# A change to a kernel

A Trainium2 kernel in Tile. Each change is traced through the code before it is run; then its result is given, and at the end why.

## The inputs

From the reference program:

~~~python
D_MODEL = 1024
BATCH = 1
SEQ = 512
DEPTH = 1
HEAD_DIM = 64
RMS_EPS = 1e-6
NEG_INF = -1e30
ATTN_SCALE = HEAD_DIM ** -0.5
POOL_WIDTH = 512
POOL_GROUPS = 4
POOL_GROUP_DIM = POOL_WIDTH // POOL_GROUPS
POOL_WINDOWS = (2, 4, 8, 16)
SWA_Q_HEADS = 8
SWA_KV_HEADS = 2
SWA_GROUP = SWA_Q_HEADS // SWA_KV_HEADS
SWA_WINDOW = 128
SWA_BLOCK = 128
SWA_WIDTH = SWA_Q_HEADS * HEAD_DIM
SWA_KV_WIDTH = SWA_KV_HEADS * HEAD_DIM
MOBA_HEADS = 8
MOBA_BLOCK = 256
MOBA_TOPK = 3
MOBA_Q_CHUNK = 64
MOBA_WIDTH = MOBA_HEADS * HEAD_DIM
N_BRANCH = 3
IN_SIZES = (POOL_WIDTH, POOL_WIDTH,
            SWA_WIDTH, SWA_KV_WIDTH, SWA_KV_WIDTH, SWA_WIDTH,
            MOBA_WIDTH, MOBA_WIDTH, MOBA_WIDTH, MOBA_WIDTH,
            N_BRANCH * D_MODEL)
IN_WIDTH = sum(IN_SIZES)
kernel_name = "hybrid_pool_swa_moba_gated_merge"
_drawn_inputs = setup_inputs
def setup_inputs(seed: int = 0) -> dict:
    key = jax.random.key(seed)
    ks = jax.random.split(key, 11)
    nrm = jax.random.normal
    x = nrm(ks[0], (BATCH, SEQ, D_MODEL), jnp.float32)
    norm_g = 1.0 + 0.05 * nrm(ks[1], (DEPTH, D_MODEL), jnp.float32)
    w_in = nrm(ks[2], (DEPTH, D_MODEL, IN_WIDTH), jnp.float32) * D_MODEL ** -0.5
    pool_w = nrm(ks[3], (DEPTH, POOL_GROUPS, POOL_GROUP_DIM, POOL_GROUP_DIM), jnp.float32) * POOL_GROUP_DIM ** -0.5
    pool_scale = 1.0 + 0.1 * nrm(ks[4], (DEPTH, POOL_WIDTH), jnp.float32)
    sink_logits = 0.5 * nrm(ks[5], (DEPTH, SWA_Q_HEADS), jnp.float32)
    w_proj_a = nrm(ks[6], (DEPTH, POOL_WIDTH, D_MODEL), jnp.float32) * POOL_WIDTH ** -0.5
    w_proj_b = nrm(ks[7], (DEPTH, SWA_WIDTH, D_MODEL), jnp.float32) * SWA_WIDTH ** -0.5
    w_proj_c = nrm(ks[8], (DEPTH, MOBA_WIDTH, D_MODEL), jnp.float32) * MOBA_WIDTH ** -0.5
    w_out = nrm(ks[9], (DEPTH, D_MODEL, D_MODEL), jnp.float32) * D_MODEL ** -0.5
    final_norm_g = 1.0 + 0.05 * nrm(ks[10], (D_MODEL,), jnp.float32)
    return {"x": x, "norm_g": norm_g, "w_in": w_in, "pool_w": pool_w, "pool_scale": pool_scale,
            "sink_logits": sink_logits, "w_proj_a": w_proj_a, "w_proj_b": w_proj_b,
            "w_proj_c": w_proj_c, "w_out": w_out, "final_norm_g": final_norm_g}
def setup_inputs(seed=0):
    import zlib
    import numpy as np
    out = dict(_drawn_inputs(seed))
    spreads = {}
    factors = {'sink_logits': 26.121}
    for name, (base, spread) in spreads.items():
        noise = np.random.default_rng([zlib.crc32(name.encode()), seed]).standard_normal(out[name].shape)
        drawn = base * np.exp(spread * noise) if base else spread * noise
        out[name] = __import__('jax').numpy.asarray(drawn.astype(out[name].dtype))
    for name, factor in factors.items():
        out[name] = (out[name] * factor).astype(out[name].dtype)
    return out
~~~

## The kernel

This version passes the check below.

~~~python
from contextlib import ExitStack
import concourse.bass as bass
import concourse.tile as tile
from concourse import mybir
from concourse._compat import with_exitstack
from concourse.masks import make_identity
F32 = mybir.dt.float32
F32R = mybir.dt.float32r
I32 = mybir.dt.int32
AF = mybir.ActivationFunctionType
OP = mybir.AluOpType
P = 128
D = 1024
S = 512
KT = D // P
NT = S // P
HD = 64
NEG = -1e30
BIG = 3e38
EPS = 1e-6
SCALE = HD ** -0.5
WINDOWS = (2, 4, 8, 16)
WIDTHS = (("ax", 512), ("az", 512), ("bq", 512), ("bk", 128), ("bv", 128), ("bz", 512),
          ("cq", 512), ("ck", 512), ("cv", 512), ("cz", 512), ("ga", D), ("gb", D), ("gc", D))
UNITS = ([("cq", i) for i in range(4)] + [("ck", 0), ("ck", 1)] + [("cv", i) for i in range(4)]
         + [("ck", 2), ("ck", 3), ("bk", 0), ("bv", 0)] + [(n, i) for n in ("bq", "ax") for i in range(4)])
PAIRS = [(n, p) for n in ("az", "bz", "cz") for p in range(2)]
LEAD = 2
EARLY = 10
START, STEP = 57, 13
ON_SCALAR = (range(4,12))
SCORE, NORM = (0, 1, 6, 6), 10
TURN_C, TURN_B = (15, 17, 21), (18, 21)
WEIGH = (27, 29)
VTURN, MIX = 12, 22
TAIL = 3
ORDER = (0, 4, 1, 5, 2, 6, 3, 7)
AFTER = 283
SUMS = (118,128,138,148)
def weight_blocks():
    names = list(UNITS) + [(n, 2 * p + f) for n, p in PAIRS for f in range(2)]
    for kind in ("ga", "gb", "gc", "pab", "pc", "wo"):
        names += [(kind, j) for j in range(KT)]
    return [(name, 512 if name[0] == "pc" else 1024) for name in names]
def weight_items():
    def seven(n, p, between=()):
        a, s13, s24, d = (((n, x, p), c) for x, c in (("A", 1024), ("S13", 1024), ("S24", 1024), ("D", 512)))
        return [a, s13, *between, s24, d]
    items = [(u, 1024) for u in UNITS]
    for n, p in PAIRS:
        items += seven(n, p)
    order = [(n, p) for n in "abc" for p in range(4)]
    proj = [(("p" + n, p), 1024) for n, p in order]
    for m, (n, p) in enumerate(order):
        items += seven("g" + n, p, proj[m - LEAD:m - LEAD + 1] if m >= LEAD else ())
    return items + proj[len(proj) - LEAD:] + [(("wo", j), 1024) for j in range(KT)]
@with_exitstack
def trunk(ctx: ExitStack, tc: tile.TileContext, a, out: bass.AP):
    nc = tc.nc
    pool = ctx.enter_context(tc.tile_pool(name="sb", bufs=1))
    psum = ctx.enter_context(tc.tile_pool(name="ps", bufs=2, space=bass.MemoryType.PSUM))
    dram = ctx.enter_context(tc.tile_pool(name="dr", bufs=1, space=bass.MemoryType.DRAM))
    def const(name, shape, dt=F32):
        return pool.tile(shape, dt, name=name, tag=name, bufs=1)
    def t2(dt, name):
        return pool.tile([P, S], dt, name=name, tag="t2", bufs=4)
    def unit(dt, name, shape=(2, S)):
        return pool.tile([P, *shape], dt, name=name, tag="u", bufs=32)
    def halves(dt, name):
        u = unit(dt, name)
        return u[:, 0, :], u[:, 1, :]
    def bank(tag, name):
        return psum.tile([P, 512], F32, name=name, tag=tag, bufs=2)
    row = {name: n for n, (name, _) in enumerate(weight_blocks())}
    items = weight_items()
    index = {name: n for n, (name, _) in enumerate(items)}
    raw_w, w_hi, w_lo = {}, {}, {}
    done = {"load": 0, "split": 0}
    def raw_tile(n):
        raw_w[n] = pool.tile([P, 1024], F32, name=f"wr{n}", tag="wr", bufs=5)
        return raw_w[n]
    def load(m):
        (kind, *part, i), cols = items[m]
        if part == ["S24"]:
            return
        t = raw_tile(m)
        if kind in ("pa", "pb", "pc"):
            r = row["pc" if kind == "pc" else "pab", 2 * i]
            c = slice(512, 1024) if kind == "pb" else slice(0, 512)
            nc.sync.dma_start(t.rearrange("p (b c) -> p b c", b=2),
                              a["w"][r:r + 2, :, c].rearrange("b p c -> p b c"))
            return
        if not part:
            nc.sync.dma_start(t[:, :cols], a["w"][row[kind, i]][:, :cols])
            return
        f1 = row[kind, 2 * i]
        if part == ["A"]:
            nc.sync.dma_start(t, a["w"][f1])
        elif part == ["D"]:
            nc.sync.dma_start(t[:, :512], a["w"][f1 + 1][:, 512:])
        else:
            nc.sync.dma_start(t.rearrange("p (b c) -> p b c", b=2),
                              a["w"][f1:f1 + 2, :, :512].rearrange("b p c -> p b c"))
            nc.gpsimd.dma_start(t, a["w"][f1 + 1], accum_op=OP.add)
    def load_upto(n):
        while done["load"] <= min(n, len(items) - 1):
            load(done["load"])
            done["load"] += 1
    def parts_of(n):
        w_hi[n] = pool.tile([P, 1024], F32R, name=f"wh{n}", tag="wh", bufs=4)
        w_lo[n] = pool.tile([P, 1024], F32R, name=f"wl{n}", tag="wl", bufs=4)
    def split_cols(n, c):
        nc.scalar.copy(w_hi[n][:, c], raw_w[n][:, c])
        (nc.gpsimd if 4 <= n < 8 else nc.vector).tensor_sub(w_lo[n][:, c], raw_w[n][:, c], w_hi[n][:, c].bitcast(F32))
    def split_upto(n):
        while done["split"] <= min(n, len(items) - 1):
            m = done["split"]
            load_upto(m)
            if "S24" in items[m][0]:
                kind, _, p = items[m][0]
                a_, s13 = (index[kind, x, p] for x in ("A", "S13"))
                raw_w[m], s13 = raw_w[a_], raw_w[s13]
                one_, two_ = slice(0, 512), slice(512, 1024)
                nc.vector.tensor_add(raw_w[m][:, one_], raw_w[m][:, one_], s13[:, two_])
                nc.vector.tensor_add(raw_w[m][:, two_], raw_w[m][:, two_], raw_w[m][:, one_])
            parts_of(m)
            split_cols(m, slice(0, items[m][1]))
            done["split"] += 1
            load_upto(m + 4)
    def weights(name, ahead=3):
        n = index[name]
        split_upto(n + ahead)
        return w_hi[n], w_lo[n]
    def split(src, name):
        hi, lo = halves(F32R, name)
        nc.scalar.copy(hi, src)
        nc.vector.tensor_sub(lo, src, hi.bitcast(F32))
        return hi, lo
    def mm3(ps, lh, ll, rh, rl, start, stop, more=False):
        nc.tensor.matmul(ps, lh, rh, start=start, stop=False, skip_group_check=more)
        nc.tensor.matmul(ps, lh, rl, start=False, stop=False, skip_group_check=more)
        nc.tensor.matmul(ps, ll, rh, start=False, stop=stop, skip_group_check=more)
    opening = ctx.enter_context(ExitStack())
    opening.enter_context(tc.manual_schedule())
    one = const("one", [P, 1])
    nc.vector.memset(one, 1.0)
    nc.scalar.sqrt(one, one)
    zero = const("zero", [P, P])
    nc.vector.memset(zero, 0.0)
    warm = bank("T", "ps_warm")
    for n in range(2):
        nc.tensor.matmul(warm, zero, zero[:, 0:1].to_broadcast([P, 512]), start=True, stop=True)
    g_sb = const("g_sb", [P, KT])
    nc.scalar.dma_start(g_sb, a["norm_g"])
    xT = [h for k in range(0, KT, 2) for h in halves(F32, f"xT{k}")]
    for n in range(2):
        raw_tile(n)
    for k in range(KT):
        nc.sync.dma_start(xT[k], a["xT"][:, k, :])
        if k % 2 == 0:
            c = slice(k * P, (k + 2) * P)
            for n in range(2):
                nc.sync.dma_start(raw_w[n][:, c], a["w"][n][:, c])
    done["load"] = 2
    load_upto(3)
    xn = [unit(F32, f"xn{t}", (D,)) for t in range(NT)]
    for t in range(NT):
        nc.sync.dma_start(xn[t], a["x"][t * P:(t + 1) * P, :])
    sink_sb = const("sink_sb", [P, 8])
    nc.gpsimd.dma_start(sink_sb, bass.AP(tensor=a["sink"].tensor, offset=a["sink"].offset, ap=[[0, P], [1, 8]]))
    psc_sb = const("psc_sb", [P, 4])
    nc.gpsimd.dma_start(psc_sb, a["pool_scale"])
    ident = const("ident", [P, P])
    make_identity(nc, ident)
    mask_c = const("mask_c", [P, 512])
    nc.gpsimd.memset(mask_c, 0.0)
    nc.gpsimd.affine_select(out=mask_c[:, 384:], in_=mask_c[:, 384:], compare_op=OP.is_ge, fill=NEG,
                            base=0, pattern=[[-1, P]], channel_multiplier=1)
    mask_s = const("mask_s", [P, 256])
    nc.gpsimd.memset(mask_s, 0.0)
    nc.gpsimd.affine_select(out=mask_s[:, :P], in_=mask_s[:, :P], compare_op=OP.is_gt, fill=NEG,
                            base=0, pattern=[[1, P]], channel_multiplier=-1)
    nc.gpsimd.affine_select(out=mask_s[:, P:], in_=mask_s[:, P:], compare_op=OP.is_ge, fill=NEG,
                            base=0, pattern=[[-1, P]], channel_multiplier=1)
    count = const("count", [P, 16], I32)
    nc.gpsimd.iota(count, pattern=[[1, 16]], base=1, channel_multiplier=0)
    inv_count = const("inv_count", [P, 16])
    nsink = const("nsink", [P, 8])
    xg = []
    for n in range(2):
        parts_of(n)
    first = [bank("big", f"acc{n}") for n in range(2)]
    for k in range(KT):
        hi, lo = halves(F32R, f"xg{k}")
        nc.scalar.activation(hi, xT[k], AF.Copy, scale=g_sb[:, k:k + 1])
        nc.vector.scalar_tensor_tensor(lo, xT[k], g_sb[:, k:k + 1], hi.bitcast(F32),
                                       op0=OP.mult, op1=OP.subtract)
        xg.append((hi, lo))
        if k % 2 == 0:
            for n in range(2):
                split_cols(n, slice(k * P, (k + 2) * P))
        for n in range(2):
            c = slice(k * P, (k + 1) * P)
            mm3(first[n], w_hi[n][:, c], w_lo[n][:, c], hi, lo, k == 0, k == KT - 1)
    nc.vector.tensor_copy(inv_count, count)
    nc.vector.reciprocal(inv_count, inv_count)
    nc.vector.tensor_scalar_mul(nsink, sink_sb, -1.0)
    done["split"] = 2
    small = const("small", [P, 32])
    rstd = const("rstd", [P, NT])
    nscale = const("nscale", [P, NT])
    rstd_bc = const("rstd_bc", [P, S])
    hT, hpair = {}, {}
    def square(t):
        junk = pool.tile([P, 1280], F32, name=f"junk{t}", tag="p", bufs=2)
        nc.scalar.activation(junk[:, :D], xn[t], AF.Square, accum_out=small[:, t:t + 1])
    def norm_rows():
        nc.vector.tensor_scalar(small[:, 4:8], small[:, 0:4], 0.25 / D, 0.25 * EPS, op0=OP.mult, op1=OP.add)
        v, y, z = small[:, 4:8], small[:, 8:12], small[:, 12:16]
        nc.scalar.sqrt(y, v)
        nc.vector.reciprocal(z, y)
        nc.vector.tensor_mul(z, z, v)
        nc.vector.tensor_add(z, z, y)
        nc.vector.reciprocal(rstd, z)
        nc.vector.tensor_scalar_mul(nscale, rstd, -SCALE)
    def norm_bcast():
        ps = bank("T", "ps_bc")
        for t in range(NT):
            nc.tensor.transpose(ps[:, t * P:(t + 1) * P], rstd[:, t:t + 1].to_broadcast([P, P]), ident)
        nc.scalar.copy(rstd_bc, ps)
    def normed(k):
        tmp = t2(F32, f"ht{k}")
        nc.vector.scalar_tensor_tensor(tmp, xT[k], g_sb[:, k:k + 1], rstd_bc, op0=OP.mult, op1=OP.mult)
        i, x = k % 4, k // 4
        if x == 0:
            hpair[i] = unit(F32R, f"hh{i}"), unit(F32R, f"hl{i}")
        hi, lo = (u[:, x, :] for u in hpair[i])
        nc.scalar.copy(hi, tmp)
        hT[k] = hi, lo, tmp
    def normed_rest(k):
        hi, lo, tmp = hT[k]
        nc.vector.tensor_sub(lo, tmp, hi.bitcast(F32))
        hT[k] = hi, lo
    parts, full, both, away = {}, {}, {}, {}
    pw = []
    vt = {}
    def aside(kind, p):
        if (kind, p) not in away:
            away[kind, p] = dram.tile([P, 2, S], F32, name=f"dr{kind}{p}", tag=f"dr{kind}{p}")
        return away[kind, p]
    def back(kind):
        for p in range(2):
            both[kind, p] = unit(F32, f"{kind}{p}")
            nc.sync.dma_start(both[kind, p], away[kind, p])
    def evacuate(u, ps):
        kind, i = u
        if kind == "ck" and UNITS.index(u) < EARLY:
            scaled = t2(F32, f"{kind}{i}s")
            nc.vector.tensor_mul(scaled, ps, rstd_bc)
            ps = scaled
        if kind in ("cq", "ck", "bq", "bk"):
            hi, lo = split(ps, f"{kind}{i}")
            top, low = slice(0, HD), slice(HD, P)
            if kind[1] == "q":
                two = parts[u] = unit(F32R, f"{kind}{i}two")
                moves = ((two, top, 0, hi, top), (two, low, 0, lo, top),
                         (two, low, 1, hi, low), (two, top, 1, lo, low))
            else:
                his, los = parts[u] = unit(F32R, f"{kind}{i}his"), unit(F32R, f"{kind}{i}los")
                moves = [(two, to, side, src, of) for two, src in ((his, hi), (los, lo))
                         for to, side, of in ((top, 0, top), (low, 0, top), (low, 1, low), (top, 1, low))]
            for two, to, side, src, of in moves:
                nc.sync.dma_start(two[to, side, :].bitcast(F32), src[of, :].bitcast(F32))
        else:
            full[u] = t2(F32, f"{kind}{i}")
            nc.scalar.copy(full[u], ps)
            if kind == "ax":
                pool_windows(i)
    def keep_v(t, ps):
        p3 = ps.rearrange("p (h d) -> p h d", h=8)
        vt[t] = unit(F32R, f"v{t}", (8, 2, HD))
        hi, lo = vt[t][:, :, 0, :], vt[t][:, :, 1, :]
        nc.scalar.activation(hi, p3, AF.Copy, scale=rstd[:, t:t + 1])
        nc.vector.scalar_tensor_tensor(lo, p3, rstd[:, t:t + 1], hi.bitcast(F32), op0=OP.mult, op1=OP.subtract)
    def turn_v(u):
        src = full.pop(u)
        ps = bank("T", "ps_v8")
        for t in range(NT):
            nc.tensor.transpose(ps[:, t * P:(t + 1) * P], src[:, t * P:(t + 1) * P], ident)
        p4 = ps.rearrange("p (t h d) -> p t h d", t=NT, h=2)
        vt["b"] = unit(F32R, "vb", (NT, 2, 2, HD))
        for n in range(2):
            hi, lo = vt["b"][:, :, n, 0, :], vt["b"][:, :, n, 1, :]
            nc.scalar.copy(hi, p4[:, :, n, :])
            nc.vector.tensor_sub(lo, p4[:, :, n, :], hi.bitcast(F32))
    def pool_windows(i):
        w = WINDOWS[i]
        x = full.pop(("ax", i))
        cur, n = x, 1
        while n < w:
            nxt = t2(F32, f"xs{i}_{n}")
            nc.gpsimd.tensor_copy(nxt[:, :n], cur[:, :n])
            nc.vector.tensor_add(nxt[:, n:], cur[:, n:], cur[:, :S - n])
            cur, n = nxt, 2 * n
        pooled = t2(F32, f"pooled{i}")
        nc.vector.scalar_tensor_tensor(pooled, cur, 1.0 / w, x, op0=OP.mult, op1=OP.subtract)
        e = w - 1
        nc.vector.tensor_mul(pooled[:, :e], cur[:, :e], inv_count[:, :e])
        nc.vector.tensor_sub(pooled[:, :e], pooled[:, :e], x[:, :e])
        parts["pooled", i] = split(pooled, f"po{i}")
    def pool_weights():
        pw_raw = t2(F32, "pw_raw")
        nc.gpsimd.dma_start(pw_raw, a["pool_w"])
        pw.extend(split(pw_raw, "pw"))
    def pool_mix(i):
        ps = bank("PV", f"ps_mix{i}")
        c = slice(i * P, (i + 1) * P)
        mm3(ps, pw[0][:, c], pw[1][:, c], *parts["pooled", i], True, True)
        o = t2(F32, f"oa{i}")
        nc.scalar.activation(o, ps, AF.Copy, scale=psc_sb[:, i:i + 1])
        nc.sync.dma_start(aside("oa", i // 2)[:, i % 2, :], o)
    heads, exps = {}, []
    class Head:
        pass
    def head(s):
        if s not in heads:
            h = heads[s] = Head()
            h.moba = s < 8
            n = s if h.moba else s - 8
            h.block, h.par = divmod(n, 2)
            h.rows = slice(h.par * HD, (h.par + 1) * HD)
            h.sink = h.block + 4 * h.par
            h.v = (lambda j: vt[j][:, n, :, :]) if h.moba else (lambda j: vt["b"][:, j, h.par, :, :])
            h.q = parts["cq" if h.moba else "bq", h.block]
            h.k = parts[("ck", h.block) if h.moba else ("bk", 0)]
            h.p = pool.tile([P, 1280], F32, name=f"p{s}", tag="p", bufs=2)
            h.st = pool.tile([P, 16], F32, name=f"st{s}", tag="st", bufs=4)
            h.pt, h.o = {}, None
        return heads[s]
    def place(h, i):
        if h.moba:
            return 64 * i * (i + 1), (i + 1) * P, 0
        return 256 * i, P if i == 0 else 256, max(0, i - 1) * P
    def score(s, i):
        h = head(s)
        at, n, k0 = place(h, i)
        wide = max(n, 192)
        ps = bank("S", f"ps_s{s}_{i}")
        qc, kc = slice(i * P, (i + 1) * P), slice(k0, k0 + wide)
        nc.tensor.matmul(ps[:, :wide], h.q[:, h.par, qc], h.k[0][:, h.par, kc], start=True, stop=False)
        nc.tensor.matmul(ps[:, :wide], h.q[:, h.par, qc], h.k[1][:, h.par, kc], start=False, stop=True)
        dst = h.p[:, at:at + n]
        if h.moba:
            mask, scale, least = mask_c[:, 512 - n:], nscale[:, i:i + 1], BIG
        else:
            mask, scale, least = mask_s[:, 256 - n:], -SCALE, nsink[:, h.sink:h.sink + 1]
        nc.vector.tensor_tensor_reduce(out=dst, in0=ps[:, :n], in1=mask, scale=scale, scalar=least,
                                       op0=OP.add, op1=OP.min, accum_out=h.st[:, i:i + 1])
        exps.append(nc.scalar.activation(dst, dst, AF.Exp, bias=h.st[:, i:i + 1], scale=-1.0,
                                         accum_out=h.st[:, 4 + i:5 + i]))
        if i == NT - 1 and not h.moba:
            exps[-1] = nc.scalar.activation(h.st[:, 8:12], h.st[:, 0:4], AF.Exp, bias=sink_sb[:, h.sink:h.sink + 1])
    def normalise(s):
        h = head(s)
        if not h.moba:
            nc.vector.tensor_add(h.st[:, 4:8], h.st[:, 4:8], h.st[:, 8:12])
        nc.vector.reciprocal(h.st[:, 12:16], h.st[:, 4:8])
        for i in range(NT):
            at, n, _ = place(h, i)
            dst = h.p[:, at:at + n]
            if s in ON_SCALAR:
                nc.scalar.activation(dst, dst, AF.Copy, scale=h.st[:, 12 + i:13 + i])
            else:
                nc.vector.tensor_scalar_mul(dst, dst, h.st[:, 12 + i:13 + i])
    def turn(s, b):
        h = head(s)
        if h.moba:
            cells = ([(0, i) for i in range(4)], [(1, i) for i in range(1, 4)],
                     [(2, 2), (2, 3), None, (3, 3)])[b]
        else:
            cells = ([(0, 0), (0, 1), (2, 2), (2, 3)], [(1, 1), (1, 2), None, (3, 3)])[b]
        ps = bank("T", f"ps_t{s}_{b}")
        x, gap = 0, None
        for cell in cells:
            if cell is None:
                gap = x
                x += 64
                continue
            j, i = cell
            at, n, k0 = place(h, i)
            off = at + j * P - k0
            nc.tensor.transpose(ps[:, x:x + P], h.p[:, off:off + P], ident)
            x += P
        hi, lo = halves(F32R, f"pt{s}_{b}")
        if gap is None:
            spans = [slice(0, x)]
        else:
            spans = [slice(0, gap), slice(gap + 64, x)]
            for t in (hi, lo):
                nc.gpsimd.memset(t[:, gap:gap + 64].bitcast(F32), 0.0)
        for c in spans:
            nc.scalar.copy(hi[:, c], ps[:, c])
            nc.vector.tensor_sub(lo[:, c], ps[:, c], hi[:, c].bitcast(F32))
        h.pt[b] = hi, lo
    def weigh(s, half):
        h = head(s)
        if h.moba:
            steps = [(0, 0, 0, 512, 0), (1, 1, 0, 384, 128), (2, 2, 0, 256, 256), (2, 3, 256, 192, 320)]
        else:
            steps = [(0, 0, 0, 256, 0), (0, 2, 256, 256, 256), (1, 1, 0, 256, 128), (1, 3, 256, 192, 320)]
        if h.o is None:
            h.o = bank("PV", f"ps_o{s}")
        for n in (0, 1) if half == 0 else (2, 3):
            b, j, x, w, q0 = steps[n]
            v = h.v(j)
            for e in range(2):
                nc.tensor.matmul(h.o[:, q0:q0 + w], v, h.pt[b][e][:, x:x + w],
                                 start=n == 0 and e == 0, stop=n == 3 and e == 1)
        if half == 1:
            kind = "oc" if h.moba else "ob"
            both_parts = t2(F32, f"op{s}")
            nc.scalar.copy(both_parts, h.o)
            o = aside(kind, h.block // 2)[h.rows, h.block % 2, :]
            nc.sync.dma_start(o, both_parts[:HD, :])
            nc.gpsimd.dma_start(o, both_parts[HD:, :], accum_op=OP.add)
    sums = {}
    def sums_ready(i):
        r = unit(F32, f"r{i}")
        s4 = unit(F32, f"s4{i}", (4, 256))
        nc.vector.tensor_add(r, *(u.bitcast(F32) for u in hpair[i]))
        b11, b21 = r[:, 0, :256], r[:, 1, :256]
        nc.vector.tensor_sub(s4[:, 0:2, :], r[:, 0, :].rearrange("p (a c) -> p a c", a=2), r[:, :, 256:])
        nc.vector.tensor_sub(s4[:, 2, :], s4[:, 1, :], b11)
        nc.vector.tensor_add(s4[:, 3, :], s4[:, 2, :], b21)
        hi, lo = unit(F32R, f"Th{i}", (4, 256)), unit(F32R, f"Tl{i}", (4, 256))
        nc.scalar.copy(hi, s4)
        nc.vector.tensor_sub(lo, s4, hi.bitcast(F32))
        sums[i] = hi, lo
    def rows_part(k0, c):
        return [(hT[k][0][:, c], hT[k][1][:, c]) for k in range(k0, k0 + 4)]
    def seven(n, p, dst, tags, between=None, function=None):
        sn = unit(F32, f"sn{n}{p}", (4, 256))
        left, right = slice(0, 256), slice(256, 512)
        pa, pb, pd = (bank(tag, f"ps_{x}{n}{p}") for tag, x in zip(tags, "abd"))
        def product(ps, part, half, h, start):
            wh, wl = weights((n, part, p))
            for i in range(4):
                c = slice(half * 512 + i * P, half * 512 + (i + 1) * P)
                mm3(ps[:, left], wh[:, c], wl[:, c], *h[i], start and i == 0, i == 3, not start)
                if i % 2 == 1:
                    tick()
            return ps[:, left]
        def total(q):
            return [(sums[i][0][:, q, :], sums[i][1][:, q, :]) for i in range(4)]
        nc.scalar.copy(sn[:, 0, :], product(pa, "A", 0, rows_part(0, left), True))
        nc.scalar.copy(sn[:, 3, :], product(pd, "S13", 0, total(1), True))
        c11 = product(pb, "A", 1, rows_part(4, left), True)
        nc.vector.tensor_add(dst[:, 0, left], c11, sn[:, 0, :])
        if between:
            between(0)
        nc.scalar.copy(sn[:, 1, :], product(pa, "S24", 0, total(2), False))
        if function:
            function(dst[:, 0, left], dst[:, 0, left])
        c21 = product(pd, "D", 0, total(3), False)
        nc.vector.tensor_sub(dst[:, 1, left], c21, sn[:, 1, :])
        nc.scalar.copy(sn[:, 2, :], product(pa, "S13", 1, total(0), False))
        nc.vector.tensor_sub(dst[:, 1, right], sn[:, 3, :], sn[:, 2, :])
        if between:
            between(1)
        c12 = product(pa, "S24", 1, rows_part(4, right), False)
        if function:
            function(dst[:, 1, :], dst[:, 1, :])
            function(dst[:, 0, right], c12, (n, p) == ("gc", 3))
        else:
            nc.scalar.copy(dst[:, 0, right], c12)
    todo = {}
    def at(chunk, f, *args):
        todo.setdefault(chunk, []).append((f, args))
    chunk_of = {u: KT * n for n, u in enumerate(UNITS)}
    for n, c in ((2, 15), (3, 16), (4, 22), (5, 28), (6, 34), (7, 40), (8, 49), (9, 57), (10, 65), (11, 73)):
        at(c, split_upto, n)
    for n, c in ((0, 17), (1, 18)):
        at(c, evacuate, UNITS[n], first[n])
    for t, c in enumerate((19, 21, 23, 25)):
        at(c, square, t)
    at(27, norm_rows)
    at(32, norm_bcast)
    for n, k in enumerate(ORDER):
        at(32 + 3 + 5 * n, normed, k)
        at(32 + 5 + 5 * n, normed_rest, k)
    at(chunk_of["ax", 0], pool_weights)
    for u in UNITS:
        if u[0] == "bv":
            at(chunk_of[u] + VTURN, turn_v, u)
        if u[0] == "ax":
            at(chunk_of[u] + MIX, pool_mix, u[1])
    for s in range(16):
        c = START + STEP * s
        for i, d in enumerate(SCORE):
            at(c + d, score, s, i)
        at(c + NORM, normalise, s)
        for b, d in enumerate(TURN_C if s < 8 else TURN_B):
            at(c + d, turn, s, b)
        for half, d in enumerate(WEIGH):
            at(c + d, weigh, s, half)
    for i2, c in enumerate(SUMS):
        at(c, sums_ready, i2)
    chunk = 15
    def tick():
        nonlocal chunk
        for f, args in todo.pop(chunk, ()):
            f(*args)
        chunk += 1
    tick()
    for n, u in enumerate(UNITS[2:], 2):
        if n == 6:
            opening.close()
        src = xg if n < EARLY else hT
        wh, wl = weights(u, 0 if n < EARLY else 2)
        if u[0] == "cv":
            if u[1] == 0:
                vb = [bank(("big", "PV")[t // 2], f"acc_v{t}") for t in range(NT)]
            for m in range(8):
                k, t = 2 * u[1] + m // 4, m % 4
                tc_, c = slice(t * P, (t + 1) * P), slice(m // 4 * 512, (m // 4 + 1) * 512)
                mm3(vb[t], src[k][0][:, tc_], src[k][1][:, tc_], wh[:, c], wl[:, c], k == 0, k == KT - 1)
                if k == KT - 1:
                    keep_v(t, vb[t])
                tick()
            continue
        ps = bank("big" if n >= 6 else "PV" if n < 4 else "S", f"acc_{u[0]}{u[1]}")
        for m in range(KT):
            k = m if n < EARLY else ORDER[m]
            c = slice(k * P, (k + 1) * P)
            mm3(ps, wh[:, c], wl[:, c], src[k][0], src[k][1], m == 0, m == KT - 1)
            if m == KT - 1:
                evacuate(u, ps)
            tick()
    for n, p in PAIRS:
        z = unit(F32, f"{n}{p}")
        seven(n, p, z, ("big", "PV", "big"))
        nc.sync.dma_start(aside(n, p), z)
    y, merged, ms = {}, {}, {}
    def gated(n):
        with tc.issue_after(exps[-1].ins):
            for p in range(2):
                z = both[n + "z", p]
                nc.scalar.activation(z, z, AF.Silu)
        for i in range(4):
            o, z = (both[kind, i // 2][:, i % 2, :] for kind in ("o" + n, n + "z"))
            nc.vector.tensor_mul(o, o, z)
            y[n, i] = split(o, f"y{n}{i}")
    def sigmoid(out_, in_, last=False):
        ins = nc.scalar.activation(out_, in_, AF.Sigmoid)
        if last:
            with tc.issue_after(ins.ins):
                nc.scalar.sqrt(one, one)
    def project(n, p, sig, f):
        wh, wl = weights(("p" + n, p))
        if n == "a" and f == 0:
            ms[p] = unit(F32, f"m{p}")
        j, m = 2 * p + f, ms[p][:, f, :]
        ps = bank("T", f"ps_p{n}{j}")
        for i in range(4):
            c = slice(f * 512 + i * P, f * 512 + (i + 1) * P)
            mm3(ps, wh[:, c], wl[:, c], *y[n, i], i == 0, i == 3)
            tick()
        if n == "a":
            nc.vector.tensor_mul(m, ps, sig[:, f, :])
        else:
            t = t2(F32, f"t{n}{j}")
            nc.vector.tensor_mul(t, ps, sig[:, f, :])
            nc.vector.tensor_add(m, m, t)
        if n == "c":
            merged[j] = split(m, f"mg{j}")
    def sigmoids():
        with tc.issue_after(exps[-1].ins):
            for sig in early:
                sigmoid(sig, sig)
    early = []
    at(AFTER - 10, back, "az")
    at(AFTER - 10, back, "oa")
    at(AFTER, gated, "a")
    at(AFTER, sigmoids)
    waiting = []
    def between(f):
        if len(waiting) > LEAD:
            project(*waiting[0], f)
            if f == 1:
                n, p, _ = waiting.pop(0)
                if p == 0 and n != "c":
                    back("ob" if n == "a" else "oc")
                    back("bz" if n == "a" else "cz")
                if p == 1 and n != "c":
                    gated("b" if n == "a" else "c")
    for m, (n, p) in enumerate((n, p) for n in "abc" for p in range(4)):
        sig = unit(F32, f"sig{n}{p}")
        if m < LEAD - 1:
            early.append(sig)
        waiting.append((n, p, sig))
        seven("g" + n, p, sig, ("big", "PV", "big" if m < LEAD else "S"), between, None if m < LEAD - 1 else sigmoid)
    while waiting:
        n, p, sig = waiting.pop(0)
        for f in range(2):
            project(n, p, sig, f)
    assert not todo, sorted(todo)
    acc = [unit(F32, f"acc{t}", (D,)) for t in range(NT)]
    for t in range(NT):
        nc.gpsimd.dma_start(acc[t], a["x"][t * P:(t + 1) * P, :])
    fg_sb = halves(F32, "fg")
    for n in range(2):
        nc.gpsimd.dma_start(fg_sb[n], bass.AP(tensor=a["fg"].tensor, offset=a["fg"].offset + n * 512,
                                              ap=[[0, P], [1, 512]]))
    last = list(range(KT - TAIL, KT))
    accs, wo = {}, {}
    prod = {}
    def tail_mm(t, hf, js, lo=0, hi=512):
        tc_, c = slice(t * P, (t + 1) * P), slice(hf * 512 + lo, hf * 512 + hi)
        new = (t, hf, lo) not in accs
        if new:
            accs[t, hf, lo] = bank({0: "S", 1: "PV", 2: "T", 3: "big"}[t] if lo == 0 else "S", f"ps_z{t}{hf}{lo}")
        for n, j in enumerate(js):
            mm3(accs[t, hf, lo][:, :hi - lo], merged[j][0][:, tc_], merged[j][1][:, tc_],
                wo[j][0][:, c], wo[j][1][:, c], new and n == 0, j == (last[0] - 1 if (t, hf) == (3, 1) and j < last[0] else KT - 1))
    for j in range(KT - TAIL):
        wo[j] = weights(("wo", j))
        for t in range(NT):
            for hf in range(2):
                tail_mm(t, hf, [j])
    c31 = slice(512, 1024)
    nc.vector.tensor_add(acc[3][:, c31], acc[3][:, c31], accs.pop((3, 1, 0)))
    for j in last:
        wo[j] = weights(("wo", j))
    ss = const("ss", [P, 48])
    def col(t, n):
        return ss[:, 12 * t + n:12 * t + n + 1]
    def tail_sum(t, hf, part, lo=0, hi=512):
        c = slice(hf * 512 + lo, hf * 512 + hi)
        add = nc.vector.tensor_add(acc[t][:, c], acc[t][:, c], accs[t, hf, lo][:, :hi - lo])
        junk = pool.tile([P, 1280], F32, name=f"sq{t}{part}", tag="p", bufs=2)
        nc.scalar.activation(junk[:, lo:hi], acc[t][:, c], AF.Square, accum_out=col(t, part))
        v = nc.vector.tensor_scalar(col(t, 3 + part), col(t, part), 0.25 / D, 0.25 * EPS if part == 0 else
                                    col(t, 2 + part), op0=OP.mult, op1=OP.add)
        return add, v
    def tail_mul(t, hf, eng, lo=0, hi=512):
        if not prod.get((t, 0)):
            prod[t, 0], prod[t, 1] = halves(F32, f"yo{t}")
        eng.tensor_mul(prod[t, hf][:, lo:hi], acc[t][:, hf * 512 + lo:hf * 512 + hi], fg_sb[hf][:, lo:hi])
    def tail_factor(t, part):
        v, y, z, r = col(t, 3 + part), col(t, 6), col(t, 7), col(t, 8)
        nc.scalar.sqrt(y, v)
        nc.vector.reciprocal(z, y)
        nc.vector.scalar_tensor_tensor(z, z, v, y, op0=OP.mult, op1=OP.add)
        nc.vector.reciprocal(r, z)
    def tail_store(t):
        rows = slice(t * P, (t + 1) * P)
        nc.vector.tensor_scalar_mul(prod[t, 1], prod[t, 1], col(t, 8))
        nc.scalar.activation(prod[t, 0], prod[t, 0], AF.Copy, scale=col(t, 8))
        for hf in (1, 0):
            nc.sync.dma_start(out[rows, hf * 512:(hf + 1) * 512], prod[t, hf])
    for t, hf in ((0, 0), (0, 1), (1, 0), (1, 1)):
        tail_mm(t, hf, last[:-1])
    for t, hf in ((0, 0), (0, 1), (1, 0), (1, 1)):
        tail_mm(t, hf, last[-1:])
        tail_sum(t, hf, hf)
        tail_mul(t, hf, nc.vector if t == 1 else nc.gpsimd)
    tail_mm(2, 0, last)
    tail_sum(2, 0, 0)
    tail_mul(2, 0, nc.gpsimd)
    tail_factor(0, 1)
    tail_factor(1, 1)
    tail_store(0)
    tail_mm(2, 1, last)
    tail_sum(2, 1, 1)
    tail_mul(2, 1, nc.gpsimd)
    tail_store(1)
    tail_factor(2, 1)
    tail_mm(3, 0, last)
    tail_sum(3, 0, 0)
    tail_mm(3, 1, last, 0, 256)
    tail_sum(3, 1, 1, 0, 256)
    tail_mm(3, 1, last, 256, 512)
    add, v = tail_sum(3, 1, 2, 256, 512)
    tail_store(2)
    tail_mul(3, 0, nc.gpsimd)
    with tc.issue_after(add.ins):
        tail_mul(3, 1, nc.vector, 0, 256)
    with tc.issue_after(v.ins):
        tail_mul(3, 1, nc.vector, 256, 512)
    tail_factor(3, 2)
    tail_store(3)
def _layout(x, norm_g, w_in, pool_w, pool_scale, sink_logits, w_proj_a, w_proj_b, w_proj_c, w_out,
            final_norm_g):
    import numpy as np
    f = lambda v: np.asarray(v)
    x, w_in, w_out = f(x)[0], f(w_in)[0], f(w_out)[0]
    cols, o = {}, 0
    for n, width in WIDTHS:
        cols[n] = w_in[:, o:o + width]
        o += width
    def pairs(v, axis):
        s = list(v.shape)
        s[axis:axis + 1] = [2, 4, HD]
        return np.swapaxes(v.reshape(s), axis, axis + 1).reshape(v.shape)
    cols["bq"], cols["bz"] = pairs(cols["bq"], 1), pairs(cols["bz"], 1)
    proj = {"a": f(w_proj_a)[0], "b": pairs(f(w_proj_b)[0], 0), "c": f(w_proj_c)[0]}
    def block(w, j):
        k = w.shape[0] // P
        return w[:, j * P:(j + 1) * P].reshape(k, P, P).transpose(1, 0, 2).reshape(P, k * P)
    blocks = weight_blocks()
    w = np.zeros((len(blocks), P, 1024), x.dtype)
    for n, ((kind, j), width) in enumerate(blocks):
        if kind == "pab":
            w[n, :, :512], w[n, :, 512:] = block(proj["a"], j), block(proj["b"], j)
        elif kind == "pc":
            w[n, :, :512] = block(proj["c"], j)
        elif kind == "wo":
            w[n] = w_out[j * P:(j + 1) * P, :]
        elif kind == "cv":
            w[n] = cols[kind][2 * j * P:2 * (j + 1) * P].reshape(2, P, 512).transpose(1, 0, 2).reshape(P, 1024)
        else:
            w[n] = block(cols[kind], j)
    return {
        "x": x,
        "xT": x.T.reshape(KT, P, S).transpose(1, 0, 2),
        "norm_g": f(norm_g)[0].reshape(KT, P).T,
        "w": w,
        "pool_w": f(pool_w)[0].transpose(1, 0, 2).reshape(P, 512),
        "pool_scale": f(pool_scale)[0].reshape(4, P).T,
        "sink": f(sink_logits)[0],
        "fg": f(final_norm_g),
    }
def kernel(**inputs):
    import numpy as _np
    import concourse.bacc as _bacc
    import concourse.tile as _tile
    from concourse import mybir as _mybir
    from concourse.bass_utils import run_bass_kernel_spmd as _run
    nc = _bacc.Bacc("TRN2", target_bir_lowering=False, num_devices=1)
    arrays, args = {}, {}
    for name, v in _layout(**inputs).items():
        v = _np.ascontiguousarray(v)
        arrays[f"in_{name}"] = v
        args[name] = nc.dram_tensor(f"in_{name}", v.shape, _mybir.dt.from_np(v.dtype), kind="ExternalInput").ap()
    out = nc.dram_tensor("out_0", (S, D), _mybir.dt.float32, kind="ExternalOutput").ap()
    with _tile.TileContext(nc) as tc:
        trunk(tc, args, out)
    r = _run(nc, [arrays], core_ids=[0])
    return r.results[0]["out_0"].reshape(1, S, D)
~~~

## The check

Each version is built for the chip and then run in the instruction-level simulator with its race detector on. The run must end, and the outputs must be finite and agree with the reference within bounds. A version can fail by a data race, a semaphore race, a deadlock, NaN or inf, wrong values, a read of memory that it has not written, or a refusal by the build. The simulator fills memory that was never written with NaN and refuses most reads of bytes that still belong to an earlier tile. Tile gives a tile its slot at its first write; tiles of one tag take their slots in the order in which the code first writes them, while other ready work may be reordered; a deadlock over slots is found when the kernel is built. The race detector takes semaphore waits and drains, with what follows from them, as order. Queue order serves between TensorE's matmuls and transposes, except in the row-tile case below; on another engine it does not order a compute instruction's write after an earlier compute instruction's read, whatever the distance. It also counts as data races, when nothing orders them, two engines on one PSUM bank and 32-partition quadrant, reads included; two matmuls from different row tiles of one tiling mode into one bank and quadrant; and two Pool instructions in which different Q7 cores both read or both write the same 16 partitions, the cores being counted from each operand's start partition. A wait on an engine's compute instruction covers its earlier compute instructions. Most reads of SBUF or PSUM bytes last written under another tensor's name are refused, padding included.

## Change 1, to the kernel above

~~~diff
--- before.py
+++ after.py
@@ -65,7 +65,7 @@
     def t2(dt, name):
         return pool.tile([P, S], dt, name=name, tag="t2", bufs=4)
     def unit(dt, name, shape=(2, S)):
-        return pool.tile([P, *shape], dt, name=name, tag="u", bufs=32)
+        return pool.tile([P, *shape], dt, name=name, tag="u", bufs=30)
     def halves(dt, name):
         u = unit(dt, name)
         return u[:, 0, :], u[:, 1, :]
@@ -77,12 +77,10 @@
     raw_w, w_hi, w_lo = {}, {}, {}
     done = {"load": 0, "split": 0}
     def raw_tile(n):
-        raw_w[n] = pool.tile([P, 1024], F32, name=f"wr{n}", tag="wr", bufs=5)
+        raw_w[n] = pool.tile([P, 1024], F32, name=f"wr{n}", tag="wr", bufs=7)
         return raw_w[n]
     def load(m):
         (kind, *part, i), cols = items[m]
-        if part == ["S24"]:
-            return
         t = raw_tile(m)
         if kind in ("pa", "pb", "pc"):
             r = row["pc" if kind == "pc" else "pab", 2 * i]
@@ -96,6 +94,12 @@
         f1 = row[kind, 2 * i]
         if part == ["A"]:
             nc.sync.dma_start(t, a["w"][f1])
+        elif part == ["S24"]:
+            nc.sync.dma_start(t, a["w"][f1])
+            nc.gpsimd.dma_start(t[:, 512:], a["w"][f1][:, :512], accum_op=OP.add)
+            s1 = raw_w[index[kind, "S13", i]][:, 512:]
+            for half in range(2):
+                nc.gpsimd.dma_start(t[:, half * 512:(half + 1) * 512], s1, accum_op=OP.add)
         elif part == ["D"]:
             nc.sync.dma_start(t[:, :512], a["w"][f1 + 1][:, 512:])
         else:
@@ -116,17 +120,10 @@
         while done["split"] <= min(n, len(items) - 1):
             m = done["split"]
             load_upto(m)
-            if "S24" in items[m][0]:
-                kind, _, p = items[m][0]
-                a_, s13 = (index[kind, x, p] for x in ("A", "S13"))
-                raw_w[m], s13 = raw_w[a_], raw_w[s13]
-                one_, two_ = slice(0, 512), slice(512, 1024)
-                nc.vector.tensor_add(raw_w[m][:, one_], raw_w[m][:, one_], s13[:, two_])
-                nc.vector.tensor_add(raw_w[m][:, two_], raw_w[m][:, two_], raw_w[m][:, one_])
             parts_of(m)
             split_cols(m, slice(0, items[m][1]))
             done["split"] += 1
-            load_upto(m + 4)
+            load_upto(m + (6 if m > 16 else 4))
     def weights(name, ahead=3):
         n = index[name]
         split_upto(n + ahead)
~~~

### Trace

1. The hunks.
- `unit`: tag "u" goes from 32 to 30 slots of [P, 1024] fp32.
- `raw_tile`: tag "wr" goes from 5 to 7 slots.
- `load`: the early return for "S24" goes, so S24 now takes its own "wr" tile.
- New S24 branch: one sync DMA of block f1, one accumulating gpsimd DMA of f1's left half into the right half, two accumulating gpsimd DMAs of S13's right half.
- `split_upto`: the two vector adds and the aliasing `raw_w[m] = raw_w[a_]` go. Lookahead becomes m + 6 when m > 16.

2. Space. A slot of either tag is 1024 × 4 = 4096 bytes per partition. "u" falls 131072 → 122880 and "wr" grows 20480 → 28672. The sum is unchanged.

3. Does S24 hold the same numbers? S13 loads [f1L | f2L], then `accum_op=OP.add` adds f2, giving [f1L+f2L | f2L+f2R]. Before, left = f1L + s13R and right = f1R + left. Now t = [f1L | f1R], right += f1L, then both halves += s13R. That gives f1L + s13R and f1R + f1L + s13R: the same sums, with another rounding order on the right. A's raw tile is no longer altered, and its only reader is its own split. Keys: `items` names are (n, x, p), so `index[kind, "S13", i]` exists and `row[kind, 2 * i]` is f1.

4. Operands. The accumulates come from gpsimd, and the Trainium skill's DMA page ties accumulate to that queue. Dtypes are all fp32, so nothing casts, and the rows stay inside their tiles on 128 partitions. The source s1 is SBUF; accumulates touch SBUF and DRAM only. Each names its destination elements once.

5. Could an accumulate overtake an earlier write? The DMA page says same-queue DMAs are not ordered and that an accumulate loses writes that land in between. The right half gets a sync write, then f1L, then s1; the left half gets a write, then s1. All go through tile `t`, so tracked write-after-write dependencies put semaphore waits between them. The two s1 accumulates hit disjoint halves. S13's own accumulate into `raw_w[S13]` is a tracked write before the s1 read. No unordered pair remains.

6. Does S13's raw tile still exist when S24 loads? S24 is one or two items after S13 (`[a, s13, *between, s24, d]`). Reuse needs seven later tiles, and the s1 reads are among S13's accessors, so its release waits for them.

7. "wr" depth. After splitting m, tiles m+1..m+6 are in flight: 6 of 7. At m = 17 the load reaches 23; during the manually scheduled opening it stays at m + 4, within 7. An S24 load depends only on an earlier tile, so no cycle starts here.

8. "u" in the opening, where code order binds. Near chunk 47: xg 8, xT 3, hpair 4, cq 4, ck0 2, ck1 split plus his/los 3, total 24. Inside 30.

9. "u" around chunk 148. Tiles that cannot be freed without later "u" writes: hpair 8, sums 8, bk 2, bq 4, vt 4, vb 1, pw 1 = 28. With s4 still live at Tl3 that is 29. cq3, ck3 and head 5's pt need no later "u" tile to finish. Then pt6_0, po0 (before tick 151), pt6_1 (152): a plain count is 31. Is pt6_0 stuck? Its only use is `steps[0]` of `weigh`, b = 0, which needs no pt6_1, so those two matmuls can issue and free it. At pt6_1 there are 28 + po0 + 1 = 30. pt6_1 is then freed by step 1 before pt6_2. It fits.

10. The six sevens for z. bq 4, bk 2, vb 1 with 16 are 23, plus sn and z and passing pt tiles; the moba tiles drain by themselves. Room remains.

11. Gates, branch a to b. At y_b3: 16 + y_a 4 + sig a2, a3 + ms 2 + ob1 + y_b 4 = 29. Next sn b0 (first written before sig b0): 16+8+2+2+1 = 29, then sig b0 30. ms2: sn b0 can finish first, because project a2's matmuls get both "T" banks without ms2 and release their weights; 16+8+3+3 = 30. Then a3's matmuls can free y_a.

12. Branch b to c is tighter, since ms is 4. Backs of oc and cz: cz is freed by in-place multiplies that take no slot. At y_c3: 16 + y_b 4 + ms 4 + sig b2, b3 + oc1 + y_c 4 = 31. Is sig b2 stuck? Project b2 needs ("pb", 2), which follows c0's A and S13 in `items`. Tag "wh" has 4 slots: b3 D, c0 A, c0 S13, pb2, reachable once b3's S24 is used, without "u". Besides weight tiles, project b allocates only "t2" and "T". So sig b2 is freed: 30.

13. Next sn c0: 16+4+4+4 + sig b3 + sn = 30. Then sig c0 would be 31 with sn live. Is y_b stuck? With sn present, copies of sn0, sn3, sn1 and sn2 run, so every c0 matmul completes: c11 sits in pb, c21 in pd, c12 in pa. That frees c0's weights, so c1 A, c1 S13 and ("pb", 3) get slots. Project b3 runs and releases y_b and sig b3, 5 tiles. sig c0 then fits easily. Ready matmuls may pass the blocked vector write, so no cycle closes.

14. Branch c and tail. At merged 2: 16 + ms 3 + y_c 4 + sigs 3 + merged 3 + sn = 30, sn being free to finish. Later 16 tiles go, leaving merged 8, acc 4, fg 1 and yo 4.

15. Removed blocks. The two vector adds took their tracked waits with them; `split_cols` now depends on the accumulates through `raw_w[m]`. All 1024 columns are written before the split, so no stale or NaN bytes are read.

16. Weighing. The values agree, the DMAs are legal and ordered, and space is unchanged. The riskiest new access is the s1 read, closed by its place one or two items after S13 in `items` and the tracked tile. The main doubt is the 30-slot tag, which reaches exactly 30 several times and relies on ready work going ahead; a deadlock found at build would be the likely failure. Forecast: the version should pass.

Verdict before the run: it passes the check (chance of passing: 75 in 100).

### Result

The version passed the check. It also gave the right result on a Trainium2 chip.

## Why change 1 passed

A near version deadlocked:

~~~text
DeadlockException: Deadlock detected!
Tile sigb0_3665 (needed by I-3721, InstTensorTensor from kernel.py::455) is waiting for a slot of tag 'u' of pool 'sb' (bufs=29); all of that tag's slots are held by Th0_1131, Th1_1256, Th2_1362, Th3_1465, Tl0_1132, Tl1_1257, Tl2_1363, Tl3_1466, hh0_396, hh1_458, hh2_524, hh3_598, hl0_397, hl1_459, hl2_525, hl3_599, m0_3381, m1_3551, siga2_3315, siga3_3485, sngb0_3666, ya0_3270, ya1_3274, ya2_3278, ya3_3282, yb0_3636, yb1_3640, yb2_3644, yb3_3648.
Tile ps_pa6_3894 (needed by I-3895, InstMatmult from kernel.py::137) is waiting for a slot of tag 'T' of pool 'ps' (bufs=2); all of that tag's slots are held by ps_pa4_3732, ps_pa5_3799.
[cut]
~~~

From that version to this one:

~~~diff
--- before.py
+++ after.py
@@ -66,5 +66,5 @@
         return pool.tile([P, S], dt, name=name, tag="t2", bufs=4)
     def unit(dt, name, shape=(2, S)):
-        return pool.tile([P, *shape], dt, name=name, tag="u", bufs=29)
+        return pool.tile([P, *shape], dt, name=name, tag="u", bufs=30)
     def halves(dt, name):
         u = unit(dt, name)
@@ -78,5 +78,5 @@
     done = {"load": 0, "split": 0}
     def raw_tile(n):
-        raw_w[n] = pool.tile([P, 1024], F32, name=f"wr{n}", tag="wr", bufs=8)
+        raw_w[n] = pool.tile([P, 1024], F32, name=f"wr{n}", tag="wr", bufs=7)
         return raw_w[n]
     def load(m):
@@ -124,5 +124,5 @@
             split_cols(m, slice(0, items[m][1]))
             done["split"] += 1
-            load_upto(m + 8)
+            load_upto(m + (6 if m > 16 else 4))
     def weights(name, ahead=3):
         n = index[name]
~~~

The tightest place the runs expose is the start of branch b in tag "u". Before `sigb0` is first written, 29 tiles are held: 8 `Th`/`Tl`, 8 `hh`/`hl`, 4 `ya`, 4 `yb`, `siga2`, `siga3`, `m0`, `m1`, `sngb0`. The near message lists exactly these with `bufs=29`, and `sigb0` waits for a thirtieth.

None can go. By the code, every read of `sngb0` writes into `dst`, which is `sigb0`. `siga2` waits for `project` of a2, whose `ms[p] = unit(F32, f"m{p}")` comes after `sigb0` in code order. `ps_pa4` and `ps_pa5` hold both "T" banks, so `ps_pa6` waits too. That the two banks wait on `m2` is read from the code, since the message is cut.

`bufs=30` admits `sigb0`. By the code, the a2 matmuls fit the two "T" banks and release their weights, S24 and D follow, `sngb0` is drained, and `m2` can take its slot. The deciding rule is in the section on the check, and the message shows it at work: tiles of one tag are first written in code order, and slots are finite. "wr" at 8 with `m + 8` did not help the near version, because the tags that the printed part of the message shows full are "u" and "T". Total space is equal: 29 + 8 = 30 + 7. The added DMAs keep the sums and are ordered by Tile's dependencies on their tiles.

The trace in hindsight. Step 11 decided it: 16+8+2+2+1 = 29 before `sigb0`, then 30, with `sngb0` able to finish before `m2`; the near message lists the same 29 tiles. Recounts agree: 24 in step 8, 28 in step 9, 31 in step 12 before `sigb2` goes, 30 in steps 13 and 14. Step 10 leaves out `pw` and the last `po` tiles, but only concludes that room remains. The "main doubt" of step 16, whether ready work passes a blocked first write, is settled for this build by the pass. Which tile gave way at each full point is not shown by any run. The right values on the chip support steps 3 to 5 for that run.

To carry over. When slots move from one tag to another in a Tile kernel, list the live tiles of the shrunken tag at each first write where it is full, and check that at least one can be released without a tile of that tag that the code first writes later, counting PSUM banks held by waiting work.
